# Semaphore wait emission in the instruction queue helper of a two-block fp32 transformer kernel

A Trainium2 kernel in raw Bass, reviewed for correctness before it was run.

## The reference

~~~python
import jax, jax.numpy as jnp
from jax import lax
import numpy as np
D_MODEL = 1024
BATCH = 1
SEQ = 512
DEPTH = 1
DN_HEADS = 4
DN_HEAD_DIM = 128
DN_WIDTH = DN_HEADS * DN_HEAD_DIM
DN_CONV = 5
DN_CHUNK = 64
N_DIR = 2
SWA_Q_HEADS = 8
SWA_KV_HEADS = 2
SWA_HEAD_DIM = 64
SWA_WIDTH = SWA_Q_HEADS * SWA_HEAD_DIM
SWA_KV_WIDTH = SWA_KV_HEADS * SWA_HEAD_DIM
WINDOW = 128
BLOCK = 128
ROPE_THETA = 10000.0
EPS = 1e-6
MIX_WIDTH = DN_WIDTH + SWA_WIDTH
SPLITS = (DN_WIDTH, DN_WIDTH, DN_WIDTH, DN_WIDTH, N_DIR * DN_HEADS, N_DIR * DN_HEADS,
          SWA_WIDTH, SWA_KV_WIDTH, SWA_KV_WIDTH, SWA_WIDTH)
IN_WIDTH = 4 * DN_WIDTH + 2 * N_DIR * DN_HEADS + 2 * SWA_WIDTH + 2 * SWA_KV_WIDTH
def rms_norm(x, w):
    xf = x.astype(jnp.float32)
    y = xf * lax.rsqrt(jnp.mean(xf * xf, axis=-1, keepdims=True) + EPS)
    return (y * w.astype(jnp.float32)).astype(x.dtype)
def l2_norm(x):
    return x * lax.rsqrt(jnp.sum(x * x, axis=-1, keepdims=True) + EPS)
def rope_tables(seq, dim):
    inv_freq = ROPE_THETA ** (-jnp.arange(0, dim, 2, dtype=jnp.float32) / dim)
    ang = jnp.arange(seq, dtype=jnp.float32)[:, None] * inv_freq[None, :]
    ang = jnp.concatenate([ang, ang], axis=-1)
    return jnp.cos(ang), jnp.sin(ang)
def rotary(x, cos, sin):
    half = x.shape[-1] // 2
    rot = jnp.concatenate([-x[..., half:], x[..., :half]], axis=-1)
    return x * cos[:, None, :] + rot * sin[:, None, :]
def centred_depthwise_conv(x, w):
    pad = (w.shape[0] - 1) // 2
    return lax.conv_general_dilated(
        x, w[:, None, :].astype(x.dtype), window_strides=(1,), padding=[(pad, pad)],
        dimension_numbers=('NWC', 'WIO', 'NWC'), feature_group_count=x.shape[-1])
def gated_delta_rule_chunked(q, k, v, g, beta):
    b, t, h, dk = q.shape
    dv = v.shape[-1]
    c = DN_CHUNK
    n = t // c
    def to_chunks(a):
        return jnp.moveaxis(a.reshape(b, n, c, h, *a.shape[3:]), 3, 1)
    q, k, v, g, beta = (to_chunks(a) for a in (q, k, v, g, beta))
    g = jnp.cumsum(g, axis=-1)
    incl = jnp.tril(jnp.ones((c, c), dtype=bool))
    strict = jnp.tril(jnp.ones((c, c), dtype=bool), -1)
    decay = jnp.exp(jnp.where(incl, g[..., :, None] - g[..., None, :], -jnp.inf))
    k_beta = k * beta[..., None]
    m = jnp.where(strict, jnp.einsum('bhncd,bhnsd->bhncs', k_beta, k) * decay, 0.0)
    eye = jnp.eye(c, dtype=q.dtype)
    t_inv = lax.linalg.triangular_solve(eye + m, jnp.broadcast_to(eye, m.shape),
                                        left_side=True, lower=True, unit_diagonal=True)
    u = jnp.einsum('bhncs,bhnse->bhnce', t_inv, v * beta[..., None])
    w = jnp.einsum('bhncs,bhnsd->bhncd', t_inv, k_beta * jnp.exp(g)[..., None])
    a_intra = jnp.where(incl, jnp.einsum('bhncd,bhnsd->bhncs', q, k) * decay, 0.0)
    def step(state, inp):
        q_i, k_i, u_i, w_i, g_i, a_i = inp
        v_new = u_i - jnp.einsum('bhcd,bhde->bhce', w_i, state)
        o = (jnp.einsum('bhcd,bhde->bhce', q_i * jnp.exp(g_i)[..., None], state)
             + jnp.einsum('bhcs,bhse->bhce', a_i, v_new))
        g_last = g_i[..., -1]
        k_dec = k_i * jnp.exp(g_last[..., None] - g_i)[..., None]
        state = state * jnp.exp(g_last)[..., None, None] + jnp.einsum('bhcd,bhce->bhde', k_dec, v_new)
        return state, o
    xs = tuple(jnp.moveaxis(a, 2, 0) for a in (q, k, u, w, g, a_intra))
    state0 = jnp.zeros((b, h, dk, dv), dtype=q.dtype)
    _, o = lax.scan(step, state0, xs)
    o = jnp.moveaxis(o, 0, 2)
    return jnp.moveaxis(o, 1, 3).reshape(b, t, h, dv)
def gated_deltanet_bidir(q, k, v, beta_logit, decay_logit, conv_w, a_log, dt_bias):
    b, s, _ = q.shape
    qkv = jax.nn.silu(centred_depthwise_conv(jnp.concatenate([q, k, v], axis=-1), conv_w))
    q, k, v = jnp.split(qkv.astype(jnp.float32), 3, axis=-1)
    q = l2_norm(q.reshape(b, s, DN_HEADS, DN_HEAD_DIM)) * (DN_HEAD_DIM ** -0.5)
    k = l2_norm(k.reshape(b, s, DN_HEADS, DN_HEAD_DIM))
    v = v.reshape(b, s, DN_HEADS, DN_HEAD_DIM)
    beta = jax.nn.sigmoid(beta_logit.astype(jnp.float32).reshape(b, s, N_DIR, DN_HEADS))
    dl = decay_logit.astype(jnp.float32).reshape(b, s, N_DIR, DN_HEADS)
    g = -jnp.exp(a_log.astype(jnp.float32)) * jax.nn.softplus(dl + dt_bias.astype(jnp.float32))
    fwd = gated_delta_rule_chunked(q, k, v, g[:, :, 0], beta[:, :, 0])
    flip = lambda a: jnp.flip(a, axis=1)
    bwd = flip(gated_delta_rule_chunked(flip(q), flip(k), flip(v), flip(g[:, :, 1]), flip(beta[:, :, 1])))
    return fwd + bwd
def windowed_gqa_with_sinks(q, k, v, q_norm_w, k_norm_w, sinks):
    b, s, _ = q.shape
    nb = s // BLOCK
    nw = WINDOW // BLOCK
    span = BLOCK + 2 * WINDOW
    grp = SWA_Q_HEADS // SWA_KV_HEADS
    cos, sin = rope_tables(s, SWA_HEAD_DIM)
    q = rotary(rms_norm(q.astype(jnp.float32).reshape(b, s, SWA_Q_HEADS, SWA_HEAD_DIM), q_norm_w), cos, sin)
    k = rotary(rms_norm(k.astype(jnp.float32).reshape(b, s, SWA_KV_HEADS, SWA_HEAD_DIM), k_norm_w), cos, sin)
    v = v.astype(jnp.float32).reshape(b, s, SWA_KV_HEADS, SWA_HEAD_DIM)
    qb = q.reshape(b, nb, BLOCK, SWA_KV_HEADS, grp, SWA_HEAD_DIM)
    def band(a):
        ap = jnp.pad(a, ((0, 0), (WINDOW, WINDOW), (0, 0), (0, 0)))
        ab = ap.reshape(b, nb + 2 * nw, BLOCK, SWA_KV_HEADS, SWA_HEAD_DIM)
        return jnp.concatenate([ab[:, i:i + nb] for i in range(2 * nw + 1)], axis=2)
    kb, vb = band(k), band(v)
    scores = jnp.einsum('bnqhgd,bnkhd->bnhgqk', qb, kb) * (SWA_HEAD_DIM ** -0.5)
    q_pos = jnp.arange(nb)[:, None] * BLOCK + jnp.arange(BLOCK)[None, :]
    k_pos = jnp.arange(nb)[:, None] * BLOCK - WINDOW + jnp.arange(span)[None, :]
    rel = k_pos[:, None, :] - q_pos[:, :, None]
    valid = (jnp.abs(rel) <= WINDOW) & (k_pos[:, None, :] >= 0) & (k_pos[:, None, :] < s)
    scores = jnp.where(valid[None, :, None, None], scores, -jnp.inf)
    sink = sinks.astype(jnp.float32).reshape(SWA_KV_HEADS, grp)[None, None, :, :, None, None]
    mx = jnp.maximum(jnp.max(scores, axis=-1, keepdims=True), sink)
    p = jnp.exp(scores - mx)
    denom = jnp.sum(p, axis=-1, keepdims=True) + jnp.exp(sink - mx)
    out = jnp.einsum('bnhgqk,bnkhd->bnqhgd', p / denom, vb)
    return out.reshape(b, s, SWA_WIDTH)
def first_inputs(seed: int = 0) -> dict:
    key = jax.random.key(seed)
    ks = jax.random.split(key, 12)
    x = jax.random.normal(ks[0], (BATCH, SEQ, D_MODEL), jnp.float32)
    norm_w = 1.0 + 0.02 * jax.random.normal(ks[1], (DEPTH, D_MODEL), jnp.float32)
    w_in = jax.random.normal(ks[2], (DEPTH, D_MODEL, IN_WIDTH), jnp.float32) * D_MODEL ** -0.5
    dn_conv_w = jax.random.normal(ks[3], (DEPTH, DN_CONV, 3 * DN_WIDTH), jnp.float32) * DN_CONV ** -0.5
    dn_a_log = jnp.log(jax.random.uniform(ks[4], (DEPTH, N_DIR, DN_HEADS), jnp.float32, 1.0, 16.0))
    dt = jnp.exp(jax.random.uniform(ks[5], (DEPTH, N_DIR, DN_HEADS), jnp.float32,
                                    float(np.log(1e-3)), float(np.log(1e-1))))
    dn_dt_bias = dt + jnp.log(-jnp.expm1(-dt))
    dn_out_norm_w = 1.0 + 0.02 * jax.random.normal(ks[6], (DEPTH, DN_HEAD_DIM), jnp.float32)
    swa_q_norm_w = 1.0 + 0.02 * jax.random.normal(ks[7], (DEPTH, SWA_HEAD_DIM), jnp.float32)
    swa_k_norm_w = 1.0 + 0.02 * jax.random.normal(ks[8], (DEPTH, SWA_HEAD_DIM), jnp.float32)
    swa_sinks = jax.random.normal(ks[9], (DEPTH, SWA_Q_HEADS), jnp.float32)
    w_out = jax.random.normal(ks[10], (DEPTH, MIX_WIDTH, D_MODEL), jnp.float32) * MIX_WIDTH ** -0.5
    return {'x': x, 'norm_w': norm_w, 'w_in': w_in, 'dn_conv_w': dn_conv_w, 'dn_a_log': dn_a_log,
            'dn_dt_bias': dn_dt_bias, 'dn_out_norm_w': dn_out_norm_w, 'swa_q_norm_w': swa_q_norm_w,
            'swa_k_norm_w': swa_k_norm_w, 'swa_sinks': swa_sinks, 'w_out': w_out}
def first_block(x, norm_w, w_in, dn_conv_w, dn_a_log, dn_dt_bias, dn_out_norm_w,
              swa_q_norm_w, swa_k_norm_w, swa_sinks, w_out):
    b, s, _ = x.shape
    cuts = []
    acc = 0
    for width in SPLITS[:-1]:
        acc += width
        cuts.append(acc)
    for l in range(DEPTH):
        h = rms_norm(x, norm_w[l])
        proj = h @ w_in[l].astype(h.dtype)
        (dn_q, dn_k, dn_v, dn_z, dn_beta, dn_decay,
         sw_q, sw_k, sw_v, sw_z) = jnp.split(proj, cuts, axis=-1)
        dn = gated_deltanet_bidir(dn_q, dn_k, dn_v, dn_beta, dn_decay,
                                  dn_conv_w[l], dn_a_log[l], dn_dt_bias[l])
        dn = rms_norm(dn, dn_out_norm_w[l]).reshape(b, s, DN_WIDTH)
        dn = dn * jax.nn.silu(dn_z.astype(jnp.float32))
        sw = windowed_gqa_with_sinks(sw_q, sw_k, sw_v, swa_q_norm_w[l], swa_k_norm_w[l], swa_sinks[l])
        sw = sw * jax.nn.silu(sw_z.astype(jnp.float32))
        mix = jnp.concatenate([dn, sw], axis=-1).astype(x.dtype)
        x = x + mix @ w_out[l].astype(x.dtype)
    return x
MIX_WIDTH_2 = D_MODEL
ATT_WIDTH = MIX_WIDTH_2 // 2
GMLP_WIDTH = MIX_WIDTH_2 - ATT_WIDTH
ATT_HEAD_DIM = 64
N_ATT_HEADS = ATT_WIDTH // ATT_HEAD_DIM
N_GMLP_GROUPS = 8
GMLP_GROUP_DIM = GMLP_WIDTH // N_GMLP_GROUPS
CHUNK = 128
Q_BLOCK = 128
D_FF = 2816
CONV_WIDTH = 3
Q_END = ATT_WIDTH
K_END = 2 * ATT_WIDTH
V_END = 3 * ATT_WIDTH
U_END = V_END + GMLP_WIDTH
G_END = U_END + GMLP_WIDTH
IN_COLS = G_END + N_ATT_HEADS
def rmsnorm(x, gain):
    xf = x.astype(jnp.float32)
    y = xf * lax.rsqrt(jnp.mean(xf * xf, axis=-1, keepdims=True) + EPS)
    return y.astype(x.dtype) * gain
def forgetting_attention(q, k, v, log_f):
    B, S, H, Dh = q.shape
    nb = S // Q_BLOCK
    c = jnp.cumsum(log_f, axis=1)
    c_k = c.transpose(0, 2, 1)[:, :, None, :]
    key_pos = jnp.arange(S)
    qb = q.reshape(B, nb, Q_BLOCK, H, Dh).transpose(1, 0, 2, 3, 4)
    cb = c.reshape(B, nb, Q_BLOCK, H).transpose(1, 0, 3, 2)
    pb = key_pos.reshape(nb, Q_BLOCK)
    scale = Dh ** -0.5
    def block(args):
        qi, ci, pi = args
        logits = jnp.einsum('bqhd,bkhd->bhqk', qi, k).astype(jnp.float32) * scale
        logits = logits + ci[..., None] - c_k
        causal = pi[:, None] >= key_pos[None, :]
        logits = jnp.where(causal, logits, -jnp.inf)
        p = jax.nn.softmax(logits, axis=-1).astype(v.dtype)
        return jnp.einsum('bhqk,bkhd->bqhd', p, v)
    out = lax.map(block, (qb, cb, pb))
    return out.transpose(1, 0, 2, 3, 4).reshape(B, S, H * Dh)
def chunked_spatial_gating(u, vg, v_gain, w_s, b_s):
    B, S, G, Dg = u.shape
    nc = S // CHUNK
    vg = rmsnorm(vg, v_gain.reshape(G, Dg))
    vc = vg.reshape(B, nc, CHUNK, G, Dg)
    w = w_s * jnp.tril(jnp.ones((CHUNK, CHUNK), dtype=w_s.dtype))
    mixed = jnp.einsum('gij,bnjgd->bnigd', w, vc) + b_s.T[None, None, :, :, None]
    return (u * mixed.reshape(B, S, G, Dg)).reshape(B, S, G * Dg)
def conv_ffn(x, w_up, conv_w, conv_b, w_down):
    h = x @ w_up
    h = lax.conv_general_dilated(
        h, conv_w[:, None, :], window_strides=(1,),
        padding=[(CONV_WIDTH - 1, 0)],
        dimension_numbers=('NWC', 'WIO', 'NWC'),
        feature_group_count=h.shape[-1]) + conv_b
    a, g = jnp.split(h, 2, axis=-1)
    return (jax.nn.silu(g) * a) @ w_down
def second_inputs(seed: int = 0) -> dict:
    key = jax.random.key(seed)
    ks = jax.random.split(key, 16)
    f32 = jnp.float32
    x = jax.random.normal(ks[0], (BATCH, SEQ, D_MODEL), f32)
    norm_mix_g = 1.0 + 0.02 * jax.random.normal(ks[1], (DEPTH, D_MODEL), f32)
    w_in = jax.random.normal(ks[2], (DEPTH, D_MODEL, IN_COLS), f32) * D_MODEL ** -0.5
    b_forget = 2.0 + 0.5 * jax.random.normal(ks[3], (DEPTH, N_ATT_HEADS), f32)
    gmlp_norm_g = 1.0 + 0.02 * jax.random.normal(ks[4], (DEPTH, GMLP_WIDTH), f32)
    w_spatial = jax.random.normal(ks[5], (DEPTH, N_GMLP_GROUPS, CHUNK, CHUNK), f32) * CHUNK ** -0.5
    b_spatial = 1.0 + 0.1 * jax.random.normal(ks[6], (DEPTH, N_GMLP_GROUPS, CHUNK), f32)
    w_out = jax.random.normal(ks[7], (DEPTH, MIX_WIDTH_2, D_MODEL), f32) * MIX_WIDTH_2 ** -0.5
    norm_ffn_g = 1.0 + 0.02 * jax.random.normal(ks[8], (DEPTH, D_MODEL), f32)
    w_up = jax.random.normal(ks[9], (DEPTH, D_MODEL, 2 * D_FF), f32) * D_MODEL ** -0.5
    conv_w = jax.random.normal(ks[10], (DEPTH, CONV_WIDTH, 2 * D_FF), f32) * CONV_WIDTH ** -0.5
    conv_b = 0.01 * jax.random.normal(ks[11], (DEPTH, 2 * D_FF), f32)
    w_down = jax.random.normal(ks[12], (DEPTH, D_FF, D_MODEL), f32) * D_FF ** -0.5
    norm_final_g = 1.0 + 0.02 * jax.random.normal(ks[13], (D_MODEL,), f32)
    return {"x": x, "norm_mix_g": norm_mix_g, "w_in": w_in, "b_forget": b_forget,
            "gmlp_norm_g": gmlp_norm_g, "w_spatial": w_spatial, "b_spatial": b_spatial,
            "w_out": w_out, "norm_ffn_g": norm_ffn_g, "w_up": w_up, "conv_w": conv_w,
            "conv_b": conv_b, "w_down": w_down, "norm_final_g": norm_final_g}
def second_block(x, norm_mix_g, w_in, b_forget, gmlp_norm_g, w_spatial, b_spatial,
              w_out, norm_ffn_g, w_up, conv_w, conv_b, w_down, norm_final_g):
    B, S, _ = x.shape
    h = x
    for layer in range(DEPTH):
        xn = rmsnorm(h, norm_mix_g[layer])
        proj = xn @ w_in[layer]
        q = proj[..., :Q_END].reshape(B, S, N_ATT_HEADS, ATT_HEAD_DIM)
        k = proj[..., Q_END:K_END].reshape(B, S, N_ATT_HEADS, ATT_HEAD_DIM)
        v = proj[..., K_END:V_END].reshape(B, S, N_ATT_HEADS, ATT_HEAD_DIM)
        log_f = jax.nn.log_sigmoid(
            (proj[..., G_END:] + b_forget[layer]).astype(jnp.float32))
        att = forgetting_attention(q, k, v, log_f)
        uv = jax.nn.gelu(proj[..., V_END:G_END])
        u = uv[..., :GMLP_WIDTH].reshape(B, S, N_GMLP_GROUPS, GMLP_GROUP_DIM)
        vg = uv[..., GMLP_WIDTH:].reshape(B, S, N_GMLP_GROUPS, GMLP_GROUP_DIM)
        sg = chunked_spatial_gating(u, vg, gmlp_norm_g[layer], w_spatial[layer], b_spatial[layer])
        mix = jnp.concatenate([att, sg], axis=-1)
        h = h + mix @ w_out[layer]
        h = h + conv_ffn(rmsnorm(h, norm_ffn_g[layer]), w_up[layer], conv_w[layer],
                         conv_b[layer], w_down[layer])
    return rmsnorm(h, norm_final_g)
def setup_inputs(seed=0):
    out = dict(first_inputs(seed))
    for name, value in second_inputs(seed + 1).items():
        if name != "x":
            out[name + "_2"] = value
    return out
def reference(
    x, norm_w, w_in, dn_conv_w, dn_a_log, dn_dt_bias, dn_out_norm_w, swa_q_norm_w, swa_k_norm_w,
    swa_sinks, w_out, norm_mix_g_2, w_in_2, b_forget_2, gmlp_norm_g_2, w_spatial_2, b_spatial_2,
    w_out_2, norm_ffn_g_2, w_up_2, conv_w_2, conv_b_2, w_down_2, norm_final_g_2,
):
    x = first_block(
        x, norm_w, w_in, dn_conv_w, dn_a_log, dn_dt_bias, dn_out_norm_w, swa_q_norm_w,
        swa_k_norm_w, swa_sinks, w_out,
    )
    return second_block(
        x, norm_mix_g_2, w_in_2, b_forget_2, gmlp_norm_g_2, w_spatial_2, b_spatial_2, w_out_2,
        norm_ffn_g_2, w_up_2, conv_w_2, conv_b_2, w_down_2, norm_final_g_2,
    )
_drawn_inputs = setup_inputs
def setup_inputs(seed=0):
    import zlib
    import numpy as np
    out = dict(_drawn_inputs(seed))
    spreads = {}
    factors = {'norm_w': 3.627,
     'dn_out_norm_w': 5.81,
     'swa_q_norm_w': 8.0,
     'swa_k_norm_w': 8.0,
     'swa_sinks': 8.0,
     'norm_mix_g_2': 3.922,
     'gmlp_norm_g_2': 31.745,
     'norm_ffn_g_2': 13.064,
     'conv_b_2': 27.709,
     'norm_final_g_2': 21.596,
     'b_spatial_2': 4.2,
     'b_forget_2': 3.957}
    for name, (base, spread) in spreads.items():
        noise = np.random.default_rng([zlib.crc32(name.encode()), seed]).standard_normal(out[name].shape)
        drawn = base * np.exp(spread * noise) if base else spread * noise
        out[name] = __import__('jax').numpy.asarray(drawn.astype(out[name].dtype))
    for name, factor in factors.items():
        out[name] = (out[name] * factor).astype(out[name].dtype)
    return out
~~~

## The kernel before

This version passed the check below.

Parts that the change does not touch are left out, as marked.

~~~python
import math
import numpy as np
import concourse.bass as bass
from concourse import mybir
F32 = mybir.dt.float32
F32R = mybir.dt.float32r
BF16 = mybir.dt.bfloat16
ALU = mybir.AluOpType
ACT = mybir.ActivationFunctionType
AX = mybir.AxisListType
KB = 1024
BASE = 16512
EPS = 1e-6
NEG = -1e30
D = 1024
T = 512
P1_CH = [(j * 128, 128) for j in range(12)]
P1_TOK = [[(2048, 16), (2576, 256)], [(2064, 512)], [(2832, 512)], [(1536, 512)]]
P2_CH = [(j * 128, 128) for j in range(8)]
P2_TOK = [(1024, 512), (1536, 512), (2048, 512)]
MIX_K = (4, 6, 0, 2)
def unit_plan():
    plan = []
    for c in P1_CH:
        plan.append(("w_in", range(8), [c], 128))
    for cols in P1_TOK:
        n = sum(w for _, w in cols)
        for k in range(0, 8, 2):
            plan.append(("w_in", range(k, k + 2), cols, n))
    for n in range(2):
        for k in MIX_K:
            plan.append(("w_out", range(k, k + 2), [(n * 512, 512)], 512))
    tok2 = [("w_in_2", range(k, k + 2), [c], 512) for c in P2_TOK for k in range(0, 8, 2)]
    plan += tok2[:4]
    plan.append(("w_in_2", range(8), [(2560, 8)], 128))
    for c in P2_CH:
        plan.append(("w_in_2", range(8), [c], 128))
    plan += tok2[4:]
    for n in range(2):
        for k in range(0, 8, 2):
            plan.append(("w_out_2", range(k, k + 2), [(n * 512, 512)], 512))
    for j in range(22):
        for half in range(2):
            plan.append(("w_up_2", range(8), [(half * 2816 + j * 128, 128)], 128))
    for k in range(22):
        plan.append(("w_down_2", range(k, k + 1), [(0, 1024)], 1024))
    return plan
def pack_weights(mats):
    parts = []
    for name, ks, cols, width in unit_plan():
        m = mats[name]
        u = np.zeros((128, len(ks), width), np.float32)
        for i, k in enumerate(ks):
            at = 0
            for c, w in cols:
                u[:, i, at:at + w] = m[k * 128:(k + 1) * 128, c:c + w]
                at += w
        parts.append(u.reshape(-1))
    return np.concatenate(parts)
CF = {}
_at = 0
for _name, _w in (("ident", 128), ("triU", 128), ("triL", 128), ("SL", 128), ("SU", 128), ("ones", 128),
                  ("LM", 14 * 128), ("cos", 256), ("sin", 256)):
    CF[_name] = (_at, _w)
    _at += _w
NCF = _at
def const_tile():
    c = np.zeros((128, NCF), np.float32)
    i = np.arange(128)[:, None]
    j = np.arange(128)[None, :]
    put = lambda name, v: c.__setitem__((slice(None), slice(CF[name][0], CF[name][0] + CF[name][1])), v)
    put("ident", i == j)
    put("triU", i <= j)
    put("triL", i >= j)
    put("SL", i > j)
    put("SU", i < j)
    put("ones", 1.0)
    lm = []
    for d in range(2):
        for lvl in range(7):
            s = 1 << lvl
            a, b = (i, j) if d == 0 else (j, i)
            lm.append(((a // (2 * s) == b // (2 * s)) & ((a // s) % 2 == 0) & ((b // s) % 2 == 1)) | (i == j))
    put("LM", np.concatenate(lm, axis=1))
    inv = (np.float32(10000.0) ** (-np.arange(0, 64, 2, dtype=np.float32) / np.float32(64))).astype(np.float32)
    ang = np.arange(512, dtype=np.float32)[:, None] * inv[None, :]
    cos = np.cos(ang.astype(np.float64)).astype(np.float32)
    sin = np.sin(ang.astype(np.float64)).astype(np.float32)
    tok = lambda a: a.reshape(4, 128, 64).transpose(1, 0, 2).reshape(128, 256)
    put("cos", tok(np.concatenate([cos, cos], axis=1)))
    put("sin", tok(np.concatenate([-sin, sin], axis=1)))
    return c
def tri_big():
    j = np.arange(896)[None, :]
    return (j >= np.arange(128)[:, None] + 384).astype(np.float32)
def sel_tile():
    s = np.zeros((96, 8, 128), np.float32)
    for h in range(8):
        for part in range(3):
            s[32 * part + h, h, :] = -8.0
    return s.reshape(96, 1024)
PP = {"dn_conv_w": (24, 60),
      "conv_w_2": (84, 132), "conv_b_2": (216, 44), "b_spatial_2": (260, 8), "b_forget_2": (268, 1)}
NPP = 272
PR = {"dn_a_log": (0, 8), "dn_dt_bias": (8, 8), "swa_sinks": (16, 8), "dn_out_norm_w": (24, 128),
      "swa_q_norm_w": (152, 64), "swa_k_norm_w": (216, 64), "gmlp_norm_g_2": (280, 512), "norm_final_g_2": (792, 1024),
      "norm_w": (1816, 1024), "norm_mix_g_2": (2840, 1024), "norm_ffn_g_2": (3864, 1024)}
NPR = 792
class Queues:
    def __init__(self, nc):
        self.q = {e: [] for e in ("pe", "act", "dve", "pool", "sp")}
        self.sem = {e: nc.alloc_semaphore("done_" + e) for e in self.q}
        self.n = dict.fromkeys(self.q, 0)
        self.waited = {e: {} for e in self.q}
    def put(self, eng, fn, waits=(), inc=True):
        for w in waits:
            if w is not None:
                sem, value = w
                if self.waited[eng].get(sem.name, 0) < value:
                    self.waited[eng][sem.name] = value
                    self.q[eng].append(lambda e, sem=sem, value=value: e.wait_ge(sem, value))
        if not inc:
            self.q[eng].append(fn)
            return None
        self.n[eng] += 1
        sem = self.sem[eng]
        self.q[eng].append(lambda e: fn(e).then_inc(sem, 1))
        return (sem, self.n[eng])
    def dma(self, eng, out, in_, sem, value, waits=()):
        self.put(eng, lambda e: e.dma_start(out, in_).then_inc(sem, 16), waits, inc=False)
        return (sem, value)
class BankFree(list):
    def __init__(self):
        super().__init__([None] * 8)
        self.held = set()
    def __setitem__(self, b, token):
        super().__setitem__(b, token)
        self.held.discard(b)
class Banks:
    def __init__(self, free, ids):
        self.free, self.ids, self.i = free, list(ids), 0
    def take(self):
        for _ in self.ids:
            b = self.ids[self.i % len(self.ids)]
            self.i += 1
            if b not in self.free.held:
                self.free.held.add(b)
                return b
        raise AssertionError("no bank is free")
def program(nc, x, wflat, cfd, ppd, prd, wsd, tbd, seld, out):
    Q = Queues(nc)
    psum = [nc.alloc_psum_tensor(f"bank{i}", [128, 512], F32) for i in range(8)]
    bfree = BankFree()
    def sb(name, shape, dt, kb):
        return nc.alloc_sbuf_tensor_at(name, shape, dt, offset=BASE + int(round(kb * KB)))
    def sem(name):
        return nc.alloc_semaphore(name)
    NS = 4
    RAW = [sb(f"raw{i}", [128, 1024], F32, 4 * i) for i in range(NS)]
    WH = [sb(f"wh{i}", [128, 1024], F32R, 16 + 4 * i) for i in range(NS)]
    WL = [sb(f"wl{i}", [128, 1024], F32R, 32 + 4 * i) for i in range(NS)]
    C0 = 48
    CT = sb("consts", [128, NCF], F32, C0)
    PT_ = sb("pparams", [128, NPP], F32, C0 + 12)
    RT = sb("rparams", [128, NPR], F32, C0 + 13.125)
    NUb = sb("nub", [128, 128], BF16, C0 + 20.25)
    NLb = sb("nlb", [128, 128], BF16, C0 + 20.5)
    IDb = sb("idb", [128, 128], BF16, C0 + 20.75)
    CE = sb("ceps", [128, 2], F32, C0 + 22.5)
    small_at = [C0 + 22.625]
    def small(name, cols, shape=None):
        t = sb(name, shape or [128, cols], F32, small_at[0])
        small_at[0] += ((cols * 4 + 31) // 32 * 32) / KB
        assert small_at[0] <= C0 + 28
        return t
    Z0 = C0 + 28
    def zb(name, shape, dt, kb):
        n = 1
        for s in shape[1:]:
            n *= s
        assert kb + n * (2 if dt == BF16 else 4) / KB <= 131.8, name
        return sb(name, shape, dt, Z0 + kb)
    def cf(name, i=0):
        a, w = CF[name]
        return CT[:, a + 128 * i:a + 128 * (i + 1)] if name == "LM" else CT[:, a:a + w]
    def pp(name, i=0, n=1, parts=128):
        a, _ = PP[name]
        return PT_[0:parts, a + i:a + i + n]
    def pr(name):
        a, w = PR[name]
        return RT[:, a:a + w]
    XH = zb("xh", [128, 8, 512], F32R, 0)
    XL = zb("xl", [128, 8, 512], F32R, 16)
    H = zb("h", [128, 4, 1024], F32, 32)
    s_c = sem("s_const")
    s_p = sem("s_params")
    s_x = [sem(f"s_x{i}") for i in range(4)]
    xv = x.rearrange("b (t p) d -> (b p) t d", p=128)
    s_id = sem("s_ident")
    s_g = sem("s_gain")
    c_id = Q.dma("act", CT[:, 0:128], cfd[:, 0:128], s_id, 16)
    def x_load(tb, waits=()):
        Q.dma("sp", H[:, tb, :], xv[:, tb, :], s_x[tb], 16, waits)
    x_load(0)
    x_load(1)
    GAIN = sb("gain", [128, 1024], F32, C0 + 16.25)
    gains = [0]
    def load_gain(name, waits, eng="sp"):
        a, w = PR[name]
        gains[0] += 16
        return Q.dma(eng, GAIN[:], prd[a:a + w].partition_broadcast(128), s_g, gains[0], waits)
    x_in = [(s_x[tb], 16) for tb in range(4)]
    t_gain = load_gain("norm_w", [x_in[0]], "act")
    c_in = (s_c, 16)
    p_in = (s_p, 32)
    plan = unit_plan()
    NU = len(plan)
    s_w = [sem(f"s_w{i}") for i in range(NS)]
    widths = [len(ks) * width for _, ks, _, width in plan]
    starts = [128 * sum(widths[:u]) for u in range(NU)]
    w_read = [None] * NU
    w_split = [None] * NU
    w_used = [None] * NU
    issued = [0, 0]
    last_split = [27]
    ring_busy = []
    def w_load(u):
        src = wflat[starts[u]:starts[u] + 128 * widths[u]].rearrange("(p n) -> p n", p=128)
        Q.dma("sp", RAW[u % NS][:, 0:widths[u]], src, s_w[u % NS], 16 * (u // NS + 1),
              [w_read[u - NS] if u >= NS else None])
    def w_prep(u):
        n = widths[u]
        raw, hi, lo = RAW[u % NS][:, 0:n], WH[u % NS][:, 0:n], WL[u % NS][:, 0:n]
        there = (s_w[u % NS], 16 * (u // NS + 1))
        free = w_used[u - NS] if u >= NS else None
        t = Q.put("act", lambda e: e.activation(hi, raw, ACT.Copy), [there, free] + ring_busy)
        t = Q.put("pool", lambda e: e.tensor_tensor(lo, raw, hi.bitcast(F32), ALU.subtract), [there, t, free])
        w_read[u] = w_split[u] = t
    def w_ahead(u):
        u = min(u, last_split[0], NU - 1)
        while issued[1] <= u:
            while issued[0] < min(issued[1] + NS, NU):
                w_load(issued[0])
                issued[0] += 1
            w_prep(issued[1])
            issued[1] += 1
        while issued[0] < min(issued[1] + NS, NU):
            w_load(issued[0])
            issued[0] += 1
    unit = [0]
    def mm(out_, l, r, start, stop, waits=(), inc=False, part=False):
        return Q.put("pe", lambda e: e.matmul(out_, l, r, start=start, stop=stop, skip_group_check=part), waits, inc)
    def tr(out_, in_, waits=(), inc=False):
        idn = cf("ident")[0:in_.shape[0], 0:in_.shape[0]]
        return Q.put("pe", lambda e: e.transpose(out_, in_, idn), list(waits) + [c_id], inc)
    def mm3(o, lh, ll, rh, rl, start, stop, waits=(), inc=False):
        mm(o, lh, rh, start, False, waits)
        mm(o, lh, rl, False, False)
        return mm(o, ll, rh, False, stop, (), inc)
    def dense_ch(bank, x_ready, halves=1):
        u = unit[0]
        unit[0] += 1
        w_ahead(u + 2)
        w = [w_split[u], bfree[bank]]
        n = T // halves
        for half in range(halves):
            ts = slice(half * n, (half + 1) * n)
            for k in range(8):
                c = slice(k * 128, (k + 1) * 128)
                t = mm3(psum[bank][:, ts], WH[u % NS][:, c], WL[u % NS][:, c], XH[:, k, ts], XL[:, k, ts], k == 0, k == 7,
                        w + x_ready[k][half * 4 // halves:(half + 1) * 4 // halves], k == 7)
        w_used[u] = t
        return t
    def dense_tok(banks, n, x_ready, evac, slot=range(8), ks=range(0, 8, 2), late=None):
        for k0 in ks:
            u = unit[0]
            unit[0] += 1
            w_ahead(u + 2)
            for tb in range(4):
                if late and k0 == ks[0] and tb > 1:
                    late(tb)
                for k in range(2):
                    c = slice(k * n, (k + 1) * n)
                    ts = slice(tb * 128, (tb + 1) * 128)
                    x = slot[k0 + k]
                    w = [w_split[u], x_ready[x][tb]] + ([bfree[banks[tb]]] if k0 + k == ks[0] else [])
                    t = mm3(psum[banks[tb]][:, 0:n], XH[:, x, ts], XL[:, x, ts], WH[u % NS][:, c],
                            WL[u % NS][:, c], k0 + k == ks[0], k0 + k == ks[-1] + 1, w, k == 1)
                if k0 == ks[-1]:
                    evac(tb, t)
            w_used[u] = t
            yield
    def dense_last(n, x_ready, slot, ks, evac, between):
        u0 = unit[0]
        unit[0] += 4
        banks = [G.take() for _ in range(4)]
        def go(i, tb):
            ts = slice(tb * 128, (tb + 1) * 128)
            for k in range(2):
                c = slice(k * n, (k + 1) * n)
                x = slot[ks[i] + k]
                t = mm3(psum[banks[tb]][:, 0:n], XH[:, x, ts], XL[:, x, ts], WH[(u0 + i) % NS][:, c], WL[(u0 + i) % NS][:, c],
                        i + k == 0, i + k == 4, [w_split[u0 + i], x_ready[x][tb], bfree[banks[tb]] if i + k == 0 else None], k == 1)
            return t
        w_ahead(u0 + 2)
        for tb in range(4):
            w_used[u0] = go(0, tb)
        w_ahead(u0 + 3)
        for tb in range(4):
            for i in (1, 2, 3):
                w_used[u0 + i] = t = go(i, tb)
            evac(banks[tb], tb, t)
            between(tb)
            if tb == 1:
                w_ahead(u0 + 4)
    t_ce = Q.put("dve", lambda e: e.memset(CE[:, 0:1], EPS))
    eps = CE[:, 0:1]
    Q.put("act", lambda e: e.activation(CE[:, 1:2], eps, ACT.Sqrt), [t_ce])
    Q.put("sp", lambda e: e.wait_ge(s_x[0], 16), (), inc=False)
# ... lines 320 to 330 left out
    SS = [small(f"ss{i}", 4) for i in range(3)]
    RS = [small(f"rs{i}", 4) for i in range(3)]
# ... lines 333 to 365 left out
    G = Banks(bfree, range(8))
    XS1 = zb("xs1", [128, 4, 1024], F32, 88)
    QK = zb("qk", [128, 8, 512], F32, 48)
    VC = zb("vc", [128, 4, 512], F32, 64)
    KT = zb("kt", [128, 4, 512], F32, 72)
    VT = zb("vt", [128, 4, 512], F32, 80)
    MIX = zb("mix", [128, 4, 1024], F32, 88)
    SWR = zb("swr", [128, 4, 640], F32, 104)
    SV = zb("sv", [128, 4, 128], F32, 114)
    R1 = zb("r1", [128, 640], F32, 122)
    R2 = zb("r2", [128, 640], F32, 124.5)
    SKT = zb("skt", [128, 512], F32, 127)
    SQT = zb("sqt", [128, 4, 512], F32, 64)
    BD = small("bd", 64, [128, 4, 16])
# ... lines 380 to 403 left out
    LNQ = small("lnq", 1)
# ... lines 405 to 448 left out
    BETA, NBETA, NGC, GG, SPA, SPB, GC, GL, EG, EGL, EL, BEG = (g4(n) for n in (
        "beta", "nbeta", "ngc", "gg", "spa", "spb", "gc", "gl", "eg", "egl", "el", "beg"))
    EA = small("ea", 8)
    NSINK = small("nsink", 8)
# ... lines 453 to 492 left out
    SSQ = small("ssq", 40, [128, 4, 10])
    t_swt = [None] * 4
    def swa_prep(t_swr):
# ... lines 496 to 501 left out
        for tb in range(4):
            R = (R1, R2)[tb % 2]
# ... lines 504 to 569 left out
    G = Banks(bfree, (4, 5, 6, 7))
# ... lines 571 to 586 left out
    MP = [zb(f"mp{c}", [128, 2, 512], F32, 4 * c) for c in range(4)]
    TT = MP
    AT = [zb(f"at{c}", [128, 2, 512], F32, 16 + 4 * c) for c in range(4)]
    def work(i, *at):
        at = dict(zip(("XF", "DD", "MR", "DT"), at))
        put = lambda n, m, dt: [at[m][0](f"{n.lower()}{i}{d}", [128, 512], dt, at[m][1][d]) for d in range(2)]
        W = {n: put(n, n, F32R) for n in at}
# ... lines 594 to 597 left out
    WORK = [work(0, *four_at(zb, 32)), work(1, *four_at(sb, 16)), work(2, *four_at(sb, 32)),
            work(3, two_at(zb, 104), two_at(zb, 108), two_at(sb, C0 + 16.25), (zb, (112, 124)))]
    O = zb("o", [128, 4, 512], F32, 104)
    PM = [zb(f"pm{i}", [128, 384], F32, 116 + 1.5 * i) for i in range(2)]
    PMT = [zb(f"pmt{i}", [128, 384], F32, 119 + 1.5 * i) for i in range(2)]
    SWO = zb("swo", [128, 512], F32, 122)
    OT = zb("ot", [128, 512], F32, 129)
    SCAN = [dict(VB=zb("vb0", [128, 512], F32, 32), KB_=zb("kb0", [128, 512], F32, 34), KD=zb("kd0", [128, 512], F32, 36),
                 NW=zb("nw0", [128, 512], F32, 38), VN=zb("vn0", [128, 512], F32, 40), S=zb("s0", [128, 512], F32, 112)),
            dict(VB=zb("vb1", [128, 512], F32, 42), KB_=zb("kb1", [128, 512], F32, 44), KD=zb("kd1", [128, 512], F32, 46),
                 NW=zb("nw1", [128, 512], F32, 64), VN=zb("vn1", [128, 512], F32, 66), S=zb("s1", [128, 512], F32, 124))]
    s_x2 = sem("s_xagain")
    RO = small("ro", 16, [128, 4, 4])
    BI = Banks(bfree, (0, 1, 2, 3, 4))
    BA = (5, 6, 7)
# ... lines 613 to 620 left out
    def invert(cb):
        W = WORK[cb]
# ... lines 623 to 628 left out
        XF, DD, DT, MR = W["XF"], W["DD"], W["DT"], W["MR"]
        f32 = lambda ts: [t_[:].bitcast(F32) for t_ in ts]
        EE, MB = ([t_[:] for t_ in W[n]] for n in ("EE", "MB"))
# ... lines 632 to 735 left out
    def scan_keys(d, r, waits):
        cb = r if d == 0 else 3 - r
        W = SCAN[d]
# ... lines 739 to 751 left out
    def scan_step(d, r):
        cb = r if d == 0 else 3 - r
        W = SCAN[d]
# ... lines 755 to 787 left out
        ov_ = O[:, cb, :]
        if o_tok[cb] is None:
            t = bfree[b] = Q.put("act", lambda e, b=b: e.activation(ov_, psum[b][:, :], ACT.Copy), [t] + scan_free[d])
        else:
# ... lines 792 to 823 left out
    MX = small("mx", 32, [128, 4, 8])
    DEN = small("den", 32, [128, 4, 8])
    ES = small("es", 32, [128, 4, 8])
# ... lines 827 to 896 left out
    BI = Banks(bfree, (4,))
# ... lines 898 to 912 left out
    BI = Banks(bfree, (0, 1, 2, 3, 4))
# ... lines 914 to 926 left out
    BI = Banks(bfree, range(8))
# ... lines 928 to 938 left out
    G = BI
# ... lines 940 to 971 left out
    x_pe[:] = [max(dn_free, key=lambda t: t[1])] * 4
    s_b2 = sem("s_b2")
    WS = zb("ws", [128, 8, 128], F32, 104)
    TB = zb("tb", [128, 896], F32, 108)
    SELF = zb("self", [96, 1024], F32, 112)
    SEL = zb("sel", [96, 8, 128], BF16, 116)
# ... lines 978 to 1005 left out
    VG = zb("vg", [128, 4, 512], F32, 80)
    MIX2 = zb("mix2", [128, 4, 1024], F32, 88)
    WST = WS
    LF = zb("lf", [8, 512], F32, 118)
    LG = zb("lg", [8, 512], F32, 120)
    VSQ = [zb(f"vsq{i}", [128, 512], F32, 118 + 2 * i) for i in range(2)]
# ... lines 1012 to 1014 left out
    LT = small("lt", 32, [128, 4, 8])
# ... lines 1016 to 1063 left out
    VSS = small("vss", 32, [128, 4, 8])
# ... lines 1065 to 1173 left out
    G = Banks(bfree, range(8))
# ... lines 1175 to 1183 left out
    AC = zb("ac", [128, 22, 512], F32, 48)
    TA = [zb(f"ta{i}", [128, 512], F32, 92 + 2 * i) for i in range(2)]
    TGG = [zb(f"tgg{i}", [128, 512], F32, 96 + 2 * i) for i in range(2)]
    AH = [zb(f"ah{i}", [128, 512], F32R, 108 + 2 * i) for i in range(4)]
    AL = [zb(f"al{i}", [128, 512], F32R, 116 + 2 * i) for i in range(4)]
# ... lines 1189 to 1250 left out
    OUT = zb("outt", [128, 4, 1024], F32, 0)
    SF = small("sf", 12, [128, 4, 3])
    s_oq = [sem("s_out0"), sem("s_out1")]
    def half(tb, n, t):
        hv = H[:, tb, n * 512:(n + 1) * 512]
# ... lines 1256 to 1334 left out
def kernel(**inputs):
# ... lines 1336 to 1340 left out
    for name, v in arrays.items():
        maps["in_" + name] = v
        args[name] = nc.dram_tensor("in_" + name, v.shape, mybir.dt.from_np(v.dtype), kind="ExternalInput").ap()
    o = nc.dram_tensor("out_0", (1, T, D), F32, kind="ExternalOutput").ap()
# ... lines 1345 to 1348 left out
~~~

## The change

The queue builder keeps one completion semaphore per engine and puts a `wait_ge` ahead of each instruction for every token it is given that the engine has not already waited for. The change leaves out waits whose token belongs to the issuing engine, since an engine takes its instructions in program order. This shortens the ACT, DVE and Pool instruction streams and removes sequencer stalls in long same-engine chains. Waits on other engines and on DMA semaphores are kept.

~~~diff
--- before.py
+++ after.py
@@ -115,8 +115,9 @@
     def put(self, eng, fn, waits=(), inc=True):
         for w in waits:
             if w is not None:
                 sem, value = w
+                if sem is self.sem[eng]: continue
                 if self.waited[eng].get(sem.name, 0) < value:
                     self.waited[eng][sem.name] = value
                     self.q[eng].append(lambda e, sem=sem, value=value: e.wait_ge(sem, value))
         if not inc:
~~~

## The check

The check is the build for the chip, then a run in the instruction-level simulator with its race detector on. The run must end, and the outputs must be finite and agree with the reference within bounds. The ways it can end:

A. it passes
B. a data race: two accesses to the same memory (SBUF, PSUM or DRAM) that nothing orders, a PSUM bank conflict among them
C. a semaphore race: a wait that different increments can meet, or an increment or clear that is not ordered with a wait and can change what the wait sees
D. deadlock or hang: instructions wait on each other for ever, whether the build finds the cycle, the simulator stops, or the run times out
E. NaN or inf turns up in an output or on the way
F. wrong values: finite, but they differ from the reference by more than the check allows
G. a read of memory that was never written or still holds another tile's data, or an access out of bounds
H. the build refuses the kernel: no space, an operand or instruction that the hardware rules do not allow, or a check of the builder such as low-precision accumulation
I. the chip stops the program with an error

## The review, before the run

**What the test matches.** `put` returns `(self.sem[eng], self.n[eng])`, so `sem is self.sem[eng]` is true for exactly the tokens of compute instructions queued earlier on the same engine. DMA tokens use `s_w`, `s_x`, `s_g`, `s_c` and the like, and are never skipped. Increments are untouched: every `put` with `inc=True` still adds 1, and each remaining threshold is unchanged. Removing waits cannot create a cycle, so D is closed. No shape, offset or dtype moves, so H is nearly closed.

**Weight ring (safe).**
- In `w_prep`, ACT writes `hi` after `[there, free] + ring_busy`, where `there` is a DMA token and `free` is PE's `w_used[u - NS]`.
- Pool writes `lo` after `[there, t, free]`, where `t` is ACT's token. All of these are cross-engine and stay.
- The reload of `RAW[u % NS]` is issued on `sp` and waits for Pool's token, which already follows ACT's read.
- PE waits for `w_split[u]`, so a WH/WL slot comes round through ACT, Pool, PE and back without an own-engine wait. `ring_busy` is the exception: its contents are not shown, and any ACT token in it is now dropped.

**PE (safe).** The accumulation matmuls already follow each other with `waits=()` and `inc=False`, and that passed. PE does not read PSUM. Bank reuse goes through `bfree[bank]`; the one setter visible is an ACT evacuation, which PE still waits for.

**`CE` (safe).** DVE writes `CE[:, 0:1]` and ACT waits for `t_ce`, a cross-engine token.

**DVE, ACT and Pool chains (not safe).** A read on the engine that produced the data was ordered only by a token passed back to `put`.
- The norms need a sum of squares in `SS`, a root and a reciprocal in `RS`, then a scaling. Any two adjacent steps on one engine form a read after write.
- Rotary work in `R1`/`R2`, the `SPA`/`SPB`/`GC`/`EG` gate chain, the inversion tiles of `WORK` and the softmax `DEN` have the same form.
- The visible `activation(ov_, psum[b][:, :], ACT.Copy), [t] + scan_free[d]` drops any ACT token in `scan_free`.

Program order does not replace these waits. The Trainium skill, "VectorE: DVE Perf Modes", states that the pipeline drain between two Vector instructions does not make a same-engine read after write safe. It reports a `[P,1]` statistic read stale as the next instruction's scalar operand, for a ScalarE accumulator too. That is the pattern of a norm. A detector that takes order from completion increments and waits sees an unordered write and read.

**DMA issued from a compute queue (not safe under any reading for a call that passes an ACT token).** `Queues.dma` goes through the same `put`: `self.put(eng, lambda e: e.dma_start(out, in_).then_inc(sem, 16), waits, inc=False)`. A DMA queued on `act` whose source or destination was last touched by ACT depends on ACT's own token. `load_gain(..., eng="act")` shows that ACT does issue DMAs, though the visible call passes the DMA token `x_in[0]`, which stays. For a call that passes an ACT token, the sequencer would start the transfer while the activation is still in the datapath. "PSUM — Partial Sum Buffer" in the Trainium skill says the sequencer waits for earlier instructions to be dispatched, not completed.

**Could it still pass?** Only if no same-engine dependence outside PE relied on such a token, or if the detector takes each engine as serial. The first is implausible in a kernel with this many Vector and Scalar chains. Nothing shown closes the second; the measured stale reads speak against it.

**Values.** If the simulator commits data in program order, the numbers may still be right, so the detector should speak before the comparison. C is unlikely because the increments of one engine keep their order.

**Least trust:** `if sem is self.sem[eng]: continue`, acting first on the early norm chain through `SS` and `RS`.

Chances: A 13%, B 79%, C 2%, D 1%, E 1%, F 2%, G 1%, H 0.5%, I 0.5%.

Forecast: B

## The result

The version failed with a data race.

~~~text
RaceCondition: Single-core race (core 0)
READ(ss0_72) without proper synchronization with prior op WRITE(ss0_72) which is Activation instruction #4, but this READ is only synchronized with Activation instructions through #0.
Prior Instruction I-539 : ACT Activation out=[dt.float32@xs1_78_set:[[4096, 128], [1, 1024]], dt.float32@ss0_72_set:[[4, 128], [1, 1]]] in=[dt.float32@h_70_set:[[4096, 128], [1, 1024]], 0, 1, 0] func=ActivationFunctionType.Square  update:S[done_act]++1
Current Instruction I-540 : ACT Activation out=[dt.float32@rs0_75_set:[[4, 128], [1, 1]]] in=[dt.float32@ss0_72_set:[[4, 128], [1, 1]], dt.float32@ceps_67_set:[[2, 128], [1, 1]], 0.0009765625, 0] func=ActivationFunctionType.Sqrt  update:S[done_act]++1
~~~

## Why

The fault is the added line `if sem is self.sem[eng]: continue` in `Queues.put`. A compute token is `(sem, self.n[eng])` with `sem = self.sem[eng]`. The test therefore matches every token that an earlier instruction of the same engine returned, and no `wait_ge` is queued for it. Each instruction queued with `inc=True` still increments its engine's semaphore, but its own engine no longer waits for that increment.

The tool names the first pair it met.
1. ACT runs a `Square` over a 1024-wide row of `h`. It writes the squares to `xs1` and a `[128, 1]` sum into one column of `ss0`. It ends with `update:S[done_act]++1`.
2. ACT then runs a `Sqrt` with that column of `ss0` as its data input, the epsilon column of `ceps` as bias and 0.0009765625 as scale, which is 1/1024. The result goes to `rs0`.

This is the mean, epsilon and root of an RMS norm. The reader needs the writer's finished sum, and both are in the ACT queue. The direct order for such a pair is a wait on `done_act` for the value the `Square` brings it to, and that is a kind of wait the new line drops.

The message gives the arithmetic: the write is "Activation instruction #4" and the read "is only synchronized with Activation instructions through #0". The detector does not count program order on ACT as an order between these two. ACT's cross-engine and DMA waits were kept, but by the tool's account none of them covered the `Square`.

The code that queues these two instructions lies in the parts left out. That the earlier version waited there is inferred: the earlier version passed, the change is one line, and that line can only remove waits on an engine's own semaphore.

**Repair.** Delete the added line. That restores the version before, which passed this check, so this repair is covered by a run. It is a cure and not a silencing: `.then_inc(sem, 1)` sits on the `Square` itself, and the restored wait holds the `Sqrt` until that increment has happened. Exempting only this norm would leave every other dropped wait in place.

A narrower form would skip own-engine waits for `pe` alone (not run). Matmuls inside an accumulation group already follow one another with `waits=()` in the version that passed. No run shows whether some PE token elsewhere is needed.

The semaphore allocation, the increments, the `waited` table, the DMA path and the rest of the kernel have nothing to do with this report.

**Not settled.** The run stopped at the first race, so the number of further pairs on ACT, DVE, Pool or DMAs issued from ACT is unknown. Whether the simulated values would have matched the reference is also unknown. The report prints no column offset within `ss0`.

## On a chip

Harm on a chip is likely: in "VectorE: DVE Perf Modes" the Trainium skill reports that on trn2, with no semaphore between, a ScalarE accumulator output used as the next instruction's `scale` operand is read stale. Here the sum is the next instruction's data input rather than its `scale`, so the measurement is close but not identical, and nothing shown ran this version on a chip.

## The review in hindsight

The forecast was right, and so was the place: "acting first on the early norm chain through `SS` and `RS`". The deciding step was to work out what the identity test matches, namely "exactly the tokens of compute instructions queued earlier on the same engine". It then asked which chains had no other order than such a token. It did not accept program order as a substitute for a completion wait.

One step fits the failing pair only loosely. "That is the pattern of a norm" compares the norm with the measured case, a statistic used as the next instruction's scalar operand, which can fit the later scaling step. In the failing pair the sum enters `Sqrt` as its data input, and the scalar operands are the epsilon bias and a constant scale. The conclusion does not depend on this, because here too the wait on the writer's completion is missing.

The section on DMAs issued from `act` and the "safe" verdict on PE were neither confirmed nor refuted, since the run ended at the first ACT pair.

## What to carry to other kernels

When a change removes waits on an engine's own semaphore, list the pairs on that engine, DMAs issued from it included, where one instruction reads or overwrites what an earlier one wrote, or overwrites what an earlier one reads, starting with an accumulator output that feeds the next instruction. Program order in one queue did not count as order between two ACT instructions here; the version that kept the waits on completion increments passed. A filter inside a shared helper acts on every call, so judge it by the most demanding engine and not by the chains that already ran without waits.
